# Staging-slot credits for the MoE weight stream: how the sync queue is held back from the last three `estage` slots

A Trainium2 kernel in raw Bass, reviewed for correctness before it was run.

## The reference

~~~python
import math
import jax, jax.numpy as jnp
from jax import lax
import numpy as np
D_MODEL = 1024
BATCH = 1
SEQ = 256
DEPTH = 2
CTX_LEN = 256
GRID_W = 64
N_HEADS = 8
QK_NOPE = 64
QK_ROPE = 32
QK_DIM = QK_NOPE + QK_ROPE
V_DIM = 64
Q_LORA = 384
KV_LORA = 256
ROPE_BASE = 10000.0
Q_BLOCK = 128
ATTN_W = N_HEADS * V_DIM
ATTN_SCALE = QK_DIM ** -0.5
POOL_WINDOWS = (2, 4, 8, 16)
POOL_GROUPS = 4
POOL_GC = 128
POOL_W = POOL_GROUPS * POOL_GC
FFT_GROUPS = 4
FFT_GC = 128
FFT_W = FFT_GROUPS * FFT_GC
N_BRANCH = 3
OFF_Q = 0
OFF_KV = OFF_Q + Q_LORA
OFF_KR = OFF_KV + KV_LORA
OFF_POOL = OFF_KR + QK_ROPE
OFF_FFT = OFF_POOL + POOL_W
OFF_GATE = OFF_FFT + FFT_W
IN_COLS = OFF_GATE + N_BRANCH * D_MODEL
D_FF = 2816
N_EXPERTS = 8
TOP_K = 2
D_FF_EXPERT = 2816
N_DENSE = (DEPTH + 1) // 2
N_MOE = DEPTH // 2
EPS = 1e-6
kernel_name = "hybrid_mla_pool_fourier_moe_dit"
def rmsnorm(x, g):
    xf = x.astype(jnp.float32)
    y = xf * lax.rsqrt(jnp.mean(xf * xf, axis=-1, keepdims=True) + EPS)
    return (y * g.astype(jnp.float32)).astype(x.dtype)
def modulate(h, shift, scale):
    return h * (1 + scale) + shift
def axial_rope_tables(n_rows, dtype):
    rows = jnp.repeat(jnp.arange(n_rows, dtype=jnp.float32), GRID_W)
    cols = jnp.tile(jnp.arange(GRID_W, dtype=jnp.float32), n_rows)
    half = QK_ROPE // 2
    inv = ROPE_BASE ** (-jnp.arange(0, half, 2, dtype=jnp.float32) / half)
    ang = jnp.stack([rows[:, None] * inv, cols[:, None] * inv], axis=1)
    return jnp.cos(ang).astype(dtype), jnp.sin(ang).astype(dtype)
def apply_axial_rope(x, cos, sin):
    nf = QK_ROPE // 4
    shp = x.shape
    xr = x.reshape(*shp[:-1], 2, 2, nf)
    mid = (1,) * (x.ndim - 3)
    c = cos.reshape(cos.shape[0], *mid, 2, nf)
    s = sin.reshape(sin.shape[0], *mid, 2, nf)
    x1 = xr[..., 0, :]
    x2 = xr[..., 1, :]
    out = jnp.stack([x1 * c - x2 * s, x2 * c + x1 * s], axis=-2)
    return out.reshape(shp)
def mla_queries(pq, g_q, w_uq):
    q = jnp.einsum('blr,rhd->blhd', rmsnorm(pq, g_q), w_uq)
    return q[..., :QK_NOPE], q[..., QK_NOPE:]
def mla_keys_values(pkv, g_kv, w_ukv):
    kv = jnp.einsum('blr,rhd->blhd', rmsnorm(pkv, g_kv), w_ukv)
    return kv[..., :QK_NOPE], kv[..., QK_NOPE:]
def attend(q_nope, q_rope, k_nope, k_rope, v):
    s = (jnp.einsum('bqhd,bkhd->bhqk', q_nope, k_nope)
         + jnp.einsum('bqhr,bkr->bhqk', q_rope, k_rope))
    p = jax.nn.softmax(s.astype(jnp.float32) * ATTN_SCALE, axis=-1).astype(v.dtype)
    return jnp.einsum('bhqk,bkhd->bqhd', p, v)
def blocked_attend(q_nope, q_rope, k_nope, k_rope, v):
    B, L = q_nope.shape[:2]
    nb = L // Q_BLOCK
    def to_blocks(t):
        return t.reshape(B, nb, Q_BLOCK, *t.shape[2:]).swapaxes(0, 1)
    out = lax.map(lambda qs: attend(qs[0], qs[1], k_nope, k_rope, v),
                  (to_blocks(q_nope), to_blocks(q_rope)))
    return out.swapaxes(0, 1).reshape(B, L, N_HEADS, V_DIM)
def multiscale_pool(p, w_pool, s_pool):
    B, L, _ = p.shape
    pg = p.reshape(B, L, POOL_GROUPS, POOL_GC).astype(jnp.float32)
    cs = jnp.cumsum(pg, axis=1)
    cs = jnp.concatenate([jnp.zeros_like(cs[:, :1]), cs], axis=1)
    win = jnp.array(POOL_WINDOWS, dtype=jnp.int32)
    left = win // 2
    right = win - 1 - left
    t = jnp.arange(L, dtype=jnp.int32)[:, None]
    hi = jnp.minimum(t + right + 1, L)
    lo = jnp.maximum(t - left, 0)
    g = jnp.arange(POOL_GROUPS, dtype=jnp.int32)[None, :]
    window_sum = cs[:, hi, g, :] - cs[:, lo, g, :]
    mean = window_sum / (hi - lo).astype(jnp.float32)[None, :, :, None]
    mixed = (mean - pg).astype(p.dtype)
    y = jnp.einsum('blgc,gcd->blgd', mixed, w_pool)
    return y.reshape(B, L, POOL_W) * s_pool
def fourier_mix(f):
    B, L, _ = f.shape
    fg = f.reshape(B, L, FFT_GROUPS, FFT_GC).astype(jnp.float32)
    fr = jnp.fft.fft2(fg, axes=(1, 3), norm='ortho').real
    return fr.reshape(B, L, FFT_W).astype(f.dtype)
def gated_merge(attn_out, pooled, fourier, gate_pre, w_oa, w_ob, w_oc, w_out):
    B, L = attn_out.shape[:2]
    g = jax.nn.sigmoid(gate_pre).reshape(B, L, N_BRANCH, D_MODEL)
    y = (g[:, :, 0] * (attn_out.reshape(B, L, ATTN_W) @ w_oa)
         + g[:, :, 1] * (pooled @ w_ob)
         + g[:, :, 2] * (fourier @ w_oc))
    return y @ w_out
def token_mixer(h_lat, h_ctx, w_in, b_gate, g_q, w_uq, g_kv, w_ukv, w_pool, s_pool,
                w_oa, w_ob, w_oc, w_out, cos, sin, with_ctx_out):
    p_lat = h_lat @ w_in
    q_nope, q_rope = mla_queries(p_lat[..., OFF_Q:OFF_KV], g_q, w_uq)
    q_rope = apply_axial_rope(q_rope, cos, sin)
    k_nope_l, v_l = mla_keys_values(p_lat[..., OFF_KV:OFF_KR], g_kv, w_ukv)
    k_rope_l = apply_axial_rope(p_lat[..., OFF_KR:OFF_POOL], cos, sin)
    p_ctx_kv = h_ctx @ w_in[:, OFF_KV:OFF_POOL]
    k_nope_c, v_c = mla_keys_values(p_ctx_kv[..., :KV_LORA], g_kv, w_ukv)
    k_rope_c = p_ctx_kv[..., KV_LORA:]
    k_nope = jnp.concatenate([k_nope_c, k_nope_l], axis=1)
    k_rope = jnp.concatenate([k_rope_c, k_rope_l], axis=1)
    v = jnp.concatenate([v_c, v_l], axis=1)
    attn_l = blocked_attend(q_nope, q_rope, k_nope, k_rope, v)
    pool_l = multiscale_pool(p_lat[..., OFF_POOL:OFF_FFT], w_pool, s_pool)
    fft_l = fourier_mix(p_lat[..., OFF_FFT:OFF_GATE])
    out_lat = gated_merge(attn_l, pool_l, fft_l, p_lat[..., OFF_GATE:] + b_gate,
                          w_oa, w_ob, w_oc, w_out)
    if not with_ctx_out:
        return out_lat, None
    p_ctx_q = h_ctx @ w_in[:, OFF_Q:OFF_KV]
    p_ctx_rest = h_ctx @ w_in[:, OFF_POOL:]
    qc_nope, qc_rope = mla_queries(p_ctx_q, g_q, w_uq)
    attn_c = attend(qc_nope, qc_rope, k_nope_c, k_rope_c, v_c)
    pool_c = multiscale_pool(p_ctx_rest[..., :POOL_W], w_pool, s_pool)
    fft_c = fourier_mix(p_ctx_rest[..., POOL_W:POOL_W + FFT_W])
    out_ctx = gated_merge(attn_c, pool_c, fft_c, p_ctx_rest[..., POOL_W + FFT_W:] + b_gate,
                          w_oa, w_ob, w_oc, w_out)
    return out_lat, out_ctx
def swiglu(h, w1, w3, w2):
    return (jax.nn.silu(h @ w1) * (h @ w3)) @ w2
def moe_swiglu(h, w_router, b_router, w1, w3, w2):
    logits = (h @ w_router).astype(jnp.float32) + b_router.astype(jnp.float32)
    top_v, top_i = lax.top_k(logits, TOP_K)
    top_w = jax.nn.softmax(top_v, axis=-1)
    combine = jnp.sum(jax.nn.one_hot(top_i, N_EXPERTS, dtype=jnp.float32) * top_w[..., None],
                      axis=-2).astype(h.dtype)
    out = jnp.zeros_like(h)
    for e in range(N_EXPERTS):
        out = out + combine[..., e:e + 1] * swiglu(h, w1[e], w3[e], w2[e])
    return out
def setup_inputs(seed: int = 0) -> dict:
    key = jax.random.key(seed)
    ks = iter(jax.random.split(key, 40))
    D = D_MODEL
    def nrm(shape, scale):
        return jax.random.normal(next(ks), shape, jnp.float32) * scale
    def gain(shape):
        return 1.0 + nrm(shape, 0.02)
    return {
        'x': nrm((BATCH, SEQ, D), 1.0),
        'c': nrm((BATCH, D), 1.0),
        'ctx': nrm((BATCH, CTX_LEN, D), 1.0),
        'c_ctx': nrm((D,), 1.0),
        'w_mod': nrm((DEPTH, D, 6 * D), 0.5 * D ** -0.5),
        'b_mod': nrm((DEPTH, 6 * D), 0.02),
        'g_norm1': gain((DEPTH, D)),
        'w_in': nrm((DEPTH, D, IN_COLS), D ** -0.5),
        'b_gate': nrm((DEPTH, N_BRANCH * D), 0.02),
        'g_q': gain((DEPTH, Q_LORA)),
        'w_uq': nrm((DEPTH, Q_LORA, N_HEADS, QK_DIM), Q_LORA ** -0.5),
        'g_kv': gain((DEPTH, KV_LORA)),
        'w_ukv': nrm((DEPTH, KV_LORA, N_HEADS, QK_NOPE + V_DIM), KV_LORA ** -0.5),
        'w_pool': nrm((DEPTH, POOL_GROUPS, POOL_GC, POOL_GC), POOL_GC ** -0.5),
        's_pool': 1.0 + nrm((DEPTH, POOL_W), 0.1),
        'w_oa': nrm((DEPTH, ATTN_W, D), ATTN_W ** -0.5),
        'w_ob': nrm((DEPTH, POOL_W, D), POOL_W ** -0.5),
        'w_oc': nrm((DEPTH, FFT_W, D), FFT_W ** -0.5),
        'w_out': nrm((DEPTH, D, D), D ** -0.5),
        'g_norm2': gain((DEPTH, D)),
        'ffn_w1': nrm((N_DENSE, D, D_FF), D ** -0.5),
        'ffn_w3': nrm((N_DENSE, D, D_FF), D ** -0.5),
        'ffn_w2': nrm((N_DENSE, D_FF, D), D_FF ** -0.5),
        'moe_router': nrm((N_MOE, D, N_EXPERTS), D ** -0.5),
        'moe_bias': nrm((N_MOE, N_EXPERTS), 0.01),
        'moe_w1': nrm((N_MOE, N_EXPERTS, D, D_FF_EXPERT), D ** -0.5),
        'moe_w3': nrm((N_MOE, N_EXPERTS, D, D_FF_EXPERT), D ** -0.5),
        'moe_w2': nrm((N_MOE, N_EXPERTS, D_FF_EXPERT, D), D_FF_EXPERT ** -0.5),
        'g_final': gain((D,)),
    }
def reference(x, c, ctx, c_ctx, w_mod, b_mod, g_norm1, w_in, b_gate, g_q, w_uq, g_kv, w_ukv,
              w_pool, s_pool, w_oa, w_ob, w_oc, w_out, g_norm2, ffn_w1, ffn_w3, ffn_w2,
              moe_router, moe_bias, moe_w1, moe_w3, moe_w2, g_final):
    B, L, D = x.shape
    n_ctx = ctx.shape[1]
    rows = L // GRID_W
    cos, sin = axial_rope_tables(rows, x.dtype)
    xc = ctx
    cond_lat = jax.nn.silu(c)
    cond_ctx = jax.nn.silu(c_ctx)
    for layer in range(DEPTH):
        last = layer == DEPTH - 1
        mod_l = (cond_lat @ w_mod[layer] + b_mod[layer])[:, None, :]
        sh1, sc1, gt1, sh2, sc2, gt2 = jnp.split(mod_l, 6, axis=-1)
        n_mc = 2 if last else 6
        mod_c = cond_ctx @ w_mod[layer][:, :n_mc * D] + b_mod[layer][:n_mc * D]
        mods_c = jnp.split(mod_c, n_mc)
        h_l = modulate(rmsnorm(x, g_norm1[layer]), sh1, sc1)
        h_c = modulate(rmsnorm(xc, g_norm1[layer]), mods_c[0], mods_c[1])
        out_l, out_c = token_mixer(h_l, h_c, w_in[layer], b_gate[layer], g_q[layer], w_uq[layer],
                                   g_kv[layer], w_ukv[layer], w_pool[layer], s_pool[layer],
                                   w_oa[layer], w_ob[layer], w_oc[layer], w_out[layer],
                                   cos, sin, not last)
        x = x + gt1 * out_l
        if not last:
            xc = xc + mods_c[2] * out_c
        h_l = modulate(rmsnorm(x, g_norm2[layer]), sh2, sc2)
        if last:
            h = h_l
        else:
            h_c = modulate(rmsnorm(xc, g_norm2[layer]), mods_c[3], mods_c[4])
            h = jnp.concatenate([h_c, h_l], axis=1)
        if layer % 2 == 0:
            y = swiglu(h, ffn_w1[layer // 2], ffn_w3[layer // 2], ffn_w2[layer // 2])
        else:
            y = moe_swiglu(h, moe_router[layer // 2], moe_bias[layer // 2],
                           moe_w1[layer // 2], moe_w3[layer // 2], moe_w2[layer // 2])
        if last:
            x = x + gt2 * y
        else:
            x = x + gt2 * y[:, n_ctx:]
            xc = xc + mods_c[5] * y[:, :n_ctx]
    return rmsnorm(x, g_final)
_drawn_inputs = setup_inputs
def setup_inputs(seed=0):
    import zlib
    import numpy as np
    out = dict(_drawn_inputs(seed))
    spreads = {}
    factors = {'ctx': 3.38,
     'g_norm1': 5.706,
     'b_gate': 8.0,
     'g_q': 8.0,
     'g_kv': 8.0,
     'g_norm2': 3.626,
     'moe_bias': 3.604,
     'g_final': 2.732}
    for name, (base, spread) in spreads.items():
        noise = np.random.default_rng([zlib.crc32(name.encode()), seed]).standard_normal(out[name].shape)
        drawn = base * np.exp(spread * noise) if base else spread * noise
        out[name] = __import__('jax').numpy.asarray(drawn.astype(out[name].dtype))
    for name, factor in factors.items():
        out[name] = (out[name] * factor).astype(out[name].dtype)
    return out
~~~

## The kernel before

This version failed with a semaphore race:

~~~text
SemaphoreRace: PE (I-13346) increments semaphore 124:e_used from 14 to 15 and is not ordered after SP (I-21746)'s wait for it >= 12, which can be met by DVE (I-6295) (incremented it to 14) and also by this update: on hardware the wait may pass after either.
~~~

Parts that the change does not touch are left out, as marked.

~~~python
import concourse.bass as bass
from concourse import mybir
from concourse.alu_op_type import AluOpType as ALU
ACT = mybir.ActivationFunctionType
F32 = mybir.dt.float32
F32R = mybir.dt.float32r
I32 = mybir.dt.int32
U32 = mybir.dt.uint32
AX = mybir.AxisListType.X
P = 128
D = 1024
KD = D // P
SEQ = 256
T = 2 * SEQ
DEPTH = 2
HEADS = 8
NOPE = 64
ROPE = 32
QK = NOPE + ROPE
VD = 64
Q_LORA = 384
KV_LORA = 256
KQ = Q_LORA // P
KKV = KV_LORA // P
SCALE = float(QK) ** -0.5
GROUPS = 4
PAD = 8
PW = SEQ + 2 * PAD
BRANCH_W = 512
KB = BRANCH_W // P
BRANCHES = 3
FF = 2816
NF = FF // P
EXPERTS = 8
EPS = 1e-6
MODS = 6 * KD
SPLIT_BLOCKS = 16
DIRECT_BLOCKS = 8
STAGE = 14
LATE = 3
TOK = 32
DIRECT = 3
DENSE_STAGE = 3
DENSE_SPLIT = 2
TILES = ["kv0", "kv1", "kr", "q0", "q1", "q2"] + [f"pool{g}" for g in range(GROUPS)] + [f"fft{g}" for g in range(GROUPS)]
NT = len(TILES)
FIRST_FFT = TILES.index("fft0")
LSS_AT, LVAR_AT, LRSTD_AT, LNORM_AT = 6, 7, (8, 11), (10, 12)
HALF = SEQ // 2
EVEN = HALF + 1
MERGE = [(j, b) for j in range(KD) for b in (1, 2)] + [(j, 0) for j in range(KD)]
NM = len(MERGE)
BESIDE = 2 * KD
UP_FIRST = 12
DOWN = [list(range(UP_FIRST)), list(range(UP_FIRST, NF))]
USLOTS = UP_FIRST
PAIR = 2
SLOTS = 96
PASSES = -(-SEQ // SLOTS)
LINE = 512
TILES_E = SLOTS // TOK
QUADS = P // TOK
HWS = (256, 224, 224)
CHUNKS = len(HWS)
BLOCKS = [hw // TOK for hw in HWS]
STARTS = [QUADS * sum(HWS[:c]) for c in range(CHUNKS)]
assert QUADS * sum(HWS) == FF
DOWNS = [[(0, b) for b in range(8)], [(1, b) for b in range(6)], [(1, 6)] + [(2, b) for b in range(7)]]
assert sum(DOWNS, []) == [(c, b) for c in range(CHUNKS) for b in range(BLOCKS[c])]
UNITS = CHUNKS * KD + sum(BLOCKS) // 2
MOE_UNITS = EXPERTS * UNITS
assert PAIR * UNITS % STAGE == 0 and EXPERTS % PAIR == 0
def expert_steps(x):
    at = UNITS * x - len(DOWNS[-1]) // 2 if x else 0
# ... lines 75 to 81 left out
LAST_DOWN = MOE_UNITS - len(DOWNS[-1]) // 2
# ... lines 83 to 99 left out
TOGETHER = [(("in", layer, 0), ("in", layer, 1)) for layer in range(DEPTH)] + [(("upg", 0), ("upu", 0))]
# ... lines 101 to 126 left out
EARLY_MODS = 2 * KD
GC = 512
GT = GC // P
GROUP_UNITS = KD // 2
EARLY_GROUPS = EARLY_MODS // GT
EARLY_UNITS = EARLY_GROUPS * GROUP_UNITS
TILE_W = 32
def early_tile(g, j):
    return g % 2 * KD + g // 2 * GT + j
MOD_TILES = [(0, j) for j in range(EARLY_MODS, MODS)] + [(1, j) for j in range(MODS)]
# ... lines 137 to 145 left out
MOD_FLUSH = [("in", 0, NT - 1), ("out", 0, KD - 2), ("upu", 4), ("down", 1, 3)]
# ... lines 147 to 160 left out
_ITEMS = HEADS * T // P
FIRST_LAYER = {
# ... lines 163 to 171 left out
_CHUNKS = EXPERTS * CHUNKS
FIRST_PASS = {
    "e_in": 16 * MOE_UNITS // STAGE, "e_used": MOE_UNITS,
    "et": _CHUNKS * TILES_E, "eu": _CHUNKS * TILES_E, "ehT": _CHUNKS,
    "sel": 2 * EXPERTS, "ga_full": 2 * (EXPERTS - 1), "xrow": 2 * (EXPERTS - 1), "gt_full": 2 * EXPERTS, "xg": 2 * EXPERTS,
# ... lines 177 to 211 left out
def build(nc, A):
# ... lines 213 to 339 left out
    ex = Region(phase)
    estage = ex.take("estage", [P, STAGE, 4 * 512])
    et = ex.take("et", [P, 2, TILES_E * HWS[0]])
    eu = ex.take("eu", [P, 2, TILES_E * HWS[0]])
    ehT = ex.take("ehT", [P, CHUNKS, TILES_E * HWS[0]])
    htok = Region(max(ex.at, nr.at))
    htok_hi = htok.take("htok_hi", [P, 2, D], F32R)
    htok_lo = htok.take("htok_lo", [P, 2, D], F32R)
    rt_logit = htok.take("rt_logit", [P, 2, EXPERTS])
    rt_top = htok.take("rt_top", [P, 2, 8])
# ... lines 350 to 372 left out
    ps = [nc.alloc_psum_tensor(f"ps{b}", [P, 512], F32) for b in range(8)]
# ... lines 374 to 377 left out
    def S(name):
        if name not in sems:
            sems[name] = nc.alloc_semaphore(name)
# ... lines 381 to 419 left out
    def last_used(p):
        return passed("e_used", p) + STAGE + MOE_UNITS
    def bank(tag):
        return ps[0 if tag == "fin" else 6]
# ... lines 424 to 436 left out
    EARLY_CONSTS = 6
    TABLES = 8
    FLUSH_TILES = [EARLY_MODS] + [EARLY_MODS + flush_units(i) for i in range(3)]
    assert FLUSH_TILES[0] >= 2 * KD and FLUSH_TILES[1] >= 3 * KD and FLUSH_TILES[2] >= 5 * KD and FLUSH_TILES[3] == MODS
    assert EARLY_MODS + flush_units(3) == DEPTH * MODS
    ctx_block = nc.Block()
    block = ctx_block.__enter__()
    @block.sync
    def _(sp):
        of_norm = [(ones, A["ones"]), (ident, A["ident"])]
        small = [
            (b_mod, A["b_mod"]), (gains, A["gains"]),
            (b_gate, A["b_gate"]), (s_pool, A["s_pool"]), (g_q, A["g_q"]), (g_kv, A["g_kv"]),
        ]
        tables = [
            (rope, A["rope"]), (dft_c, A["dft_c"]), (dft_l, A["dft_l"]), (inv_n, A["inv_n"]),
            (router, A["router"]), (r_bias, A["r_bias"]), (iota, A["iota"]), (before, A["before"]),
        ]
        assert len(small) == EARLY_CONSTS and len(tables) == TABLES
        def load_small(t, a):
            full = tuple(slice(None) for _ in t.shape)
            return sp.dma_start(t[full], a)
        def load_split(u):
            if u >= DENSE_STAGE:
                sp.wait_ge(S("lo_done"), u - DENSE_STAGE + 1)
            sp.dma_start(stage[:, u % DENSE_STAGE, :], A["split"][u]).then_inc(S(f"split_in{u % DENSE_STAGE}"), 16)
        load_small(cond_in, A["cond"]).then_inc(S("cond_in"), 16)
        for t, a in of_norm:
            load_small(t, a).then_inc(S("ones_in"), 16)
        for k in range(0, KD, 2):
            sp.dma_start(xT[:, k:k + 2, :], A["x"][:, k:k + 2, :]).then_inc(S(f"x_in{k // 4}"), 16)
        def early(u):
            return (mw_a, mw_b)[u // (EARLY_UNITS // 2)][:, u % (EARLY_UNITS // 2), :, :]
        for u in range(EARLY_UNITS):
            sp.dma_start(early(u), A["early"][u]).then_inc(S(f"early_in{u // GROUP_UNITS}"), 16)
            if u == GROUP_UNITS - 1:
                for t, a in small:
                    load_small(t, a).then_inc(S("consts"), 16)
            if u % GROUP_UNITS == GROUP_UNITS - 1 and u // GROUP_UNITS in (1, 2):
                load_split(u // GROUP_UNITS - 1)
        sp.dma_start(gw[:, :, :], A["cond_rows"]).then_inc(S("cond_rows1"), 16)
        def load_direct(n):
            if n >= DIRECT:
                s, v = direct_used(n - DIRECT)
                sp.wait_ge(s, v)
            sp.dma_start(dw[:, n % DIRECT, :, :], A["direct"][n]).then_inc(S(f"direct_in{n % DIRECT}"), 16)
        for at, (kind, n) in enumerate(load_order(walk, direct_at)):
            if at < 2:
                assert (kind, n) == ("s", at)
                continue
            if at == 3:
                for t, a in tables:
                    load_small(t, a).then_inc(S("tables"), 16)
            if kind == "s" and n == walk.first[("in", 1, 0)] // SPLIT_BLOCKS:
                sp.wait_ge(S("y_hi"), KD)
                for t, a in tables[1:4]:
                    load_small(t, a).then_inc(S("tables_again"), 16)
            if kind == "d":
                load_direct(n)
            else:
                load_split(n)
        def experts(p):
            with sp.Fori(0, EXPERTS // PAIR) as e2:
                v0 = e2 * (PAIR * UNITS)
                for w in range(PAIR * UNITS):
                    cols = unit_columns(PAIR * UNITS + w)
                    sp.wait_ge(S("e_used"), passed("e_used", p) + v0 + (w + 1))
                    sp.dma_start(estage[:, w % STAGE, 0:cols], A["moe"][bass.ds(v0 + w, 1), :, 0:cols].rearrange("a p n -> p (a n)"))\
                        .then_inc(S(f"e_in{w % STAGE}"), 16)
        experts(0)
        sp.wait_ge(S("most_ready"), 1)
        most_r = sp.value_load(most_i[0:1, 0:1], min_val=0, max_val=SEQ)
        with sp.If(most_r > SLOTS):
            for p in range(1, PASSES):
                experts(p)
        for name, count, k in (("out_d", 2, 2), ("out_a", 2, 0), ("out_d", 4, 6), ("out_a", 4, 4)):
            sp.wait_ge(S(name), count)
            sp.dma_start(A["out"][:, k:k + 2, :], o_fin[:, k:k + 2, :]).then_inc(S("out_written"), 16)
        sp.wait_ge(S("out_written"), 16 * 4)
    @block.scalar
    def _(act):
        split_at = [0]
        def split_hi(upto):
            while split_at[0] < min(upto, walk.units):
                u = split_at[0]
                act.wait_ge(S(f"split_in{u % DENSE_STAGE}"), 16 * (u // DENSE_STAGE + 1))
                if u >= DENSE_SPLIT:
                    act.wait_ge(S("walked"), walk.unit(u - DENSE_SPLIT))
                act.activation(whi[:, u % DENSE_SPLIT, :, :], stage[:, u % DENSE_STAGE, :].rearrange("p (b c) -> p b c", c=P), ACT.Copy)\
                    .then_inc(S("hi_done"), 1)
                split_at[0] += 1
        def square(tag, first, k):
            if tag == "n1_0":
                if k % 4 == 0:
                    act.wait_ge(S(f"x_in{k // 4}"), 16 * 2)
            elif tag == "fin":
                act.wait_ge(S("fn_add"), k + 1)
            elif tag == "n1_1":
                act.wait_ge(S("x_ffn"), KD + k + 1)
            else:
                act.wait_ge(S("x_mix"), KD * int(tag[3]) + k + 1)
            if k >= 3 and tag != "fin":
                act.wait_ge(S("norm_add"), added(tag, k - 2))
            act.activation(squares(tag)[:, square_slot(tag, k), 0:T - first], xT[:, k, first:T], ACT.Square).then_inc(S("norm_sq"), 1)
        def root(tag, first):
            n = T - first
            act.wait_ge(S("norm_var"), nth(tag) + 1)
            act.activation(std[:, 0:n // P], var[:, 0:n // P], ACT.Sqrt).then_inc(S("norm_std"), 1)
        def norm(tag, first):
            n = T - first
            if tag != "n1_0":
                root(tag, first)
            if tag == "fin":
                for n, k in enumerate((0, 1, 4, 5)):
                    act.wait_ge(S("fin_nt"), n // 2 + 1)
                    act.activation(o_fin[:, k, :], nt[:, n // 2, n % 2 * SEQ:n % 2 * SEQ + SEQ], ACT.Copy,
                                   scale=gains[:, 2 * DEPTH, k:k + 1]).then_inc(S("out_a"), 1)
                return
            i = int(tag[1]) - 1
            layer = int(tag[3])
            parts = [(s, s * SEQ - first) for s in (0, 1) if s * SEQ >= first]
            slots = KD * SEQ // n
            def hi(k):
                act.wait_ge(S("norm_hf"), scaled(tag, k))
                if shared(tag, k):
                    act.wait_ge(S("norm_hf2"), KD // 2 * nth(tag) + k // 2 + 1)
                act.activation(h_hi[:, k, first:T], hslot(k, n), ACT.Copy).then_inc(S("norm_hhi"), 1)
            if tag == "n1_0":
                act.wait_ge(S("first_coef"), 2)
            else:
                act.wait_ge(S("norm_coef"), 2 * nth(tag) + 2)
            for k in range(KD):
# ... lines 569 to 592 left out
        for layer in range(DEPTH):
# ... lines 594 to 604 left out
            for j, name in enumerate(TILES):
# ... lines 606 to 609 left out
                act.wait_ge(S("walked"), walk.tile("in", layer, j))
# ... lines 611 to 683 left out
            def gate_tanh(m):
                split_hi(walk.units_up_to("gate", layer, m) + 1)
                j, b = MERGE[m]
                act.wait_ge(S("walked"), walk.tile("gate", layer, m))
# ... lines 688 to 725 left out
            if layer == 0:
                def hidden_hi(i):
                    act.wait_ge(S("fu"), i + 1)
                    if i >= USLOTS:
                        act.wait_ge(S("walked"), walk.tile("down", 0, KD - 1))
                    act.activation(u_hi[:, i % USLOTS, :], fu[:, i % 2, :], ACT.Copy).then_inc(S("u_hi"), 1)
                for half, ks in enumerate(DOWN):
                    for i in ks:
                        split_hi(walk.units_up_to("upu", i) + 1)
                        act.wait_ge(S("walked"), walk.tile("upg", i))
# ... lines 736 to 749 left out
        def experts(p):
            used = S("e_used")
            def gathered_rows(e, x):
                for f in range(2):
# ... lines 754 to 764 left out
            def rows_hi(e, x, v0, upto):
                act.wait_ge(used, passed("e_used", p) + v0 * STAGE + (STAGE + upto))
                act.wait_ge(S("w_slot"), passed("w_slot", p) + e + x)
                act.wait_ge(S("sc_full"), passed("sc_full", p) + e * 4 + 4 * x)
# ... lines 769 to 774 left out
            def silu(c_, v0, x, c, upto):
                cc = x * CHUNKS + c
                act.wait_ge(used, passed("e_used", p) + v0 * STAGE + (STAGE + upto))
                for t in range(TILES_E):
                    act.activation(et[:, cc % 2, t * HWS[c]:(t + 1) * HWS[c]], up_bank(x, c, t)[:, 0:HWS[c]], ACT.Silu).then_inc(S("et"), 1)
# ... lines 780 to 804 left out
            else:
                with act.Fori(0, EXPERTS // PAIR - 1) as e2:
                    for x in (1, 2):
                        expert(e2 * PAIR, e2 * (PAIR * UNITS // STAGE), e2 * (PAIR * CHUNKS), x)
            expert(0, 0, 0, EXPERTS - 1)
            act.activation(warm[:, p:p + 1], ones[:, 0:1], ACT.Sqrt)
# ... lines 811 to 814 left out
        def last_rows_hi(p, tag, n):
            act.wait_ge(S("e_used"), last_used(p - 1))
            slot = w_slot[0:SLOTS, (EXPERTS - 1) % 2:(EXPERTS - 1) % 2 + 1]
            act.activation(y_rows[0:SLOTS, 0:2, 0:SEQ], ps[3][0:SLOTS, :].rearrange("p (a c) -> p a c", a=2), ACT.Copy, scale=slot)\
# ... lines 819 to 832 left out
    def _(dve):
# ... lines 834 to 901 left out
        def coefs(layer, i):
            for s in (0, 1):
                at = (3 * i + 1) * KD
                if (layer, i, s) == (1, 1, 0):
                    dve.sem_inc(S("norm_coef"), 1)
                    continue
                dve.scalar_tensor_tensor(coef[:, 2 * layer + i, s, :], mod[:, layer, s, at:at + KD], 1.0,
# ... lines 909 to 964 left out
        for layer in range(DEPTH):
# ... lines 966 to 969 left out
            for j, name in enumerate(TILES):
                split_lo(walk.units_up_to("in", layer, j) + 1)
                if name == "kr":
                    dve.wait_ge(S("walked"), walk.tile("in", layer, j))
# ... lines 974 to 1075 left out
                else:
                    added = earlier("y_add", layer) + (j if b == 2 else KD + j)
                    if added:
                        dve.wait_ge(S("y_add"), added)
                    dve.scalar_tensor_tensor(gm[:, 0:T - lc], gate[:, 0:T - lc], 1.0, o, ALU.add, ALU.mult)\
                        .then_inc(S("o_used"), 1)
                    dve.wait_ge(S("o_used"), earlier("o_used", layer) + m + 1)
                    dve.tensor_tensor(yacc[:, j, lc:T], yacc[:, j, lc:T], gm[:, 0:T - lc], ALU.add)\
                        .then_inc(S("y_add"), 1)
            def after_merge(m):
                split_lo(walk.units_up_to("gate", layer, m) + 1)
                if layer == 0 and m == BESIDE:
                    cond_rows(2)
                mod_units("gate", layer, m)
            head_rope(0)
            dve.memset(qT[32:64, 1, :], 0.0).then_inc(S("zeros"), 1)
            dve.memset(kT[32:64, 1, :], 0.0).then_inc(S("zeros"), 1)
            for n in range(len(todo) + 3):
                if n >= 3 and (n - 3) % per == per - 1:
                    head_out((n - 3) // per)
                if n < len(todo):
                    row_max(n)
                    if n % per == 0 and todo[n][0] + 1 < HEADS:
                        head_rope(todo[n][0] + 1)
                if 1 <= n <= len(todo):
                    for m, half in halves(layer, n - 1):
                        if half == 1:
                            merge(m)
                if n < len(todo):
                    normalise(n)
                if 1 <= n <= len(todo):
                    for m, half in halves(layer, n - 1):
                        if half == 1:
                            after_merge(m)
            def merged_lo(j):
                dve.wait_ge(S("y_hi"), earlier("y_hi", layer) + j + 1)
                dve.scalar_tensor_tensor(ym_lo[:, j, lc:T], yacc[:, j, lc:T], 0.5, ym_hi[:, j, lc:T], ALU.mult, ALU.subtract)\
                    .then_inc(S("y_lo"), 1)
            for m in range(BESIDE, NM):
                merge(m)
                if m == NM - 1:
                    merged_lo(m - BESIDE - 1)
                    merged_lo(m - BESIDE)
                after_merge(m)
                if BESIDE < m < NM - 1:
                    merged_lo(m - BESIDE - 1)
            for j in range(KD):
                split_lo(walk.units_up_to("out", layer, j) + 1)
                if j >= 2:
                    add_square(f"n2_{layer}", lc, j - 1)
                dve.wait_ge(S("walked"), walk.tile("out", layer, j))
                for s in streams(layer):
                    at = s * SEQ
                    ins = dve.scalar_tensor_tensor(xT[:, j, at:at + SEQ], ps[4 + j % 2][:, at - lc:at - lc + SEQ],
                                                   mod[:, layer, s, 2 * KD + j:2 * KD + j + 1],
                                                   xT[:, j, at:at + SEQ], ALU.mult, ALU.add)
                ins.then_inc(S("x_mix"), 1)
                mod_units("out", layer, j)
                if ("out", layer, j) == MOD_FLUSH[1]:
                    mods(0, FLUSH_TILES[1], FLUSH_TILES[2])
                    dve.wait_ge(S("mods"), 8)
                    coefs(0, 1)
                if layer == DEPTH - 1 and j == KD - 1:
                    dve.wait_ge(S("lo_done"), walk.units)
                    dve.sem_inc(S("e_used"), STAGE - LATE)
            norm(f"n2_{layer}", lc)
            if layer == 0:
                for half, ks in enumerate(DOWN):
                    for i in ks:
                        split_lo(walk.units_up_to("upu", i) + 1)
                        dve.wait_ge(S("ft"), i + 1)
                        dve.wait_ge(S("walked"), walk.tile("upu", i))
                        if i >= 2:
                            dve.wait_ge(S("u_hi"), i - 1)
                        dve.tensor_tensor(fu[:, i % 2, :], ft[:, i % 2, :], ps[2 + i % 2][:, :], ALU.mult).then_inc(S("fu"), 1)
                        split_lo(walk.units_up_to("upu", i) + 2)
                        dve.wait_ge(S("u_hi"), i + 1)
                        dve.tensor_tensor(u_lo[:, i % USLOTS, :], fu[:, i % 2, :], u_hi[:, i % USLOTS, :], ALU.subtract)\
                            .then_inc(S("u_lo"), 1)
                        mod_units("upu", i)
                        if ("upu", i) == MOD_FLUSH[2]:
                            mods(0, FLUSH_TILES[2], FLUSH_TILES[3])
                    for j in range(KD):
                        split_lo(walk.units_up_to("down", half, j) + 1)
                        if half == 1 and j >= 2:
                            add_square("n1_1", 0, j - 1)
                        dve.wait_ge(S("walked"), walk.tile("down", half, j))
                        if half == 1:
                            dve.wait_ge(S("x_ffn"), j + 1)
                        for s in (0, 1):
                            at = s * SEQ
                            ins = dve.scalar_tensor_tensor(xT[:, j, at:at + SEQ], ps[4 + j % 2][:, at:at + SEQ],
                                                           mod[:, 0, s, 5 * KD + j:5 * KD + j + 1],
                                                           xT[:, j, at:at + SEQ], ALU.mult, ALU.add)
                        ins.then_inc(S("x_ffn"), 1)
                        mod_units("down", half, j)
                mods(1, 0, MODS)
                dve.wait_ge(S("mods"), 12)
                coefs(1, 0)
                coefs(1, 1)
        chain = [0]
        def step(ins):
            chain[0] += 1
            ins.then_inc(S("rt_step"), 1)
            dve.wait_ge(S("rt_step"), chain[0])
        dve.wait_ge(S("lg_full"), 1)
        step(dve.tensor_tensor(rt_logit[:, :, :], ps[7][:, 0:2 * EXPERTS].rearrange("p (t e) -> p t e", t=2),
                               r_bias[:, :].unsqueeze(1).to_broadcast([P, 2, EXPERTS]), ALU.add))
        for t in range(2):
            step(dve.max(rt_top[:, t, :], rt_logit[:, t, :]))
            step(dve.max_index(rt_index[:, t, :], rt_top[:, t, :], rt_logit[:, t, :]))
        step(dve.tensor_copy(rt_indexf[:, :, :], rt_index[:, :, :]))
        step(dve.tensor_tensor(rt_one[:, :, :, :], iota[:, 0:EXPERTS].unsqueeze(1).unsqueeze(1).to_broadcast([P, 2, 2, EXPERTS]),
                               rt_indexf[:, :, 0:2].unsqueeze(3).to_broadcast([P, 2, 2, EXPERTS]), ALU.is_equal))
        dve.tensor_tensor(mask[:, :, :], rt_one[:, :, 0, :], rt_one[:, :, 1, :], ALU.add).then_inc(S("mask"), 1)
        dve.tensor_tensor(rt_w[:, :, 0:1], rt_top[:, :, 1:2], rt_top[:, :, 0:1], ALU.subtract).then_inc(S("rt_diff"), 1)
        dve.wait_ge(S("mask"), 1)
        step(dve.memset(posm[:, :, :, :], -1.0))
        dve.wait_ge(S("cnt_full"), 1)
        place = posm[:, 0, :, 0:EXPERTS]
        step(dve.scalar_tensor_tensor(place, ps[7][:, 32:48].rearrange("p (t e) -> p t e", t=2), 1.0, mask[:, :, :], ALU.add, ALU.mult))
        step(dve.tensor_scalar(place, place, 1.0, None, ALU.subtract))
        def most_of_all():
            for n in range(1, PASSES):
                step(dve.tensor_scalar(posm[:, n, :, 0:EXPERTS], place, float(n * SLOTS), None, ALU.subtract))
            dve.wait_ge(S("most_full"), 1)
            step(dve.tensor_reduce(most[:, :], ps[4][:, 0:EXPERTS], AX, ALU.max))
            dve.tensor_copy(most_i[:, :], most[:, :]).then_inc(S("most_ready"), 1)
        def combine():
# ... lines 1205 to 1213 left out
            for n, (b, q) in enumerate(((3, 3), (4, 0), (4, 3))):
                dve.tensor_copy(y_d[n * TOK:(n + 1) * TOK, :], ps[b][q * TOK:(q + 1) * TOK, :]).then_inc(done, 1)
            for n in (1, 2):
                rows = slice(n * TOK, (n + 1) * TOK)
                dve.wait_ge(done, count + n + 1)
                dve.tensor_tensor(y_d[rows, :], y_d[rows, :], ps[4][rows, :], ALU.add).then_inc(done, 1)
            dve.wait_ge(done, count + 5)
        def experts(p):
            def select(e, x):
                if x or p:
                    dve.wait_ge(S("st_full"), passed("st_full", p) + e + x)
                for t in range(2):
                    dve.tensor_scalar(sel[:, t, :], iota[:, 0:SLOTS], one_of(posm[:, p, t, :], e, x), None, ALU.is_equal).then_inc(S("sel"), 1)
            def rows_lo(e, x, used_by):
                dve.wait_ge(S("e_used"), used_by)
                part_rows(S("y_d"), passed("y_d", p) + e * 5 + 5 * (x - 1))
                slot = w_slot[0:SLOTS, (x - 1) % 2:(x - 1) % 2 + 1]
                dve.wait_ge(S("w_slot"), passed("w_slot", p) + e + x)
                at = passed("y_hi_e", p) + e * 2 + 2 * x
                dve.wait_ge(S("y_hi_e"), at - 1)
                dve.scalar_tensor_tensor(y_rows[0:SLOTS, 4:6, 0:SEQ], ps[3][0:SLOTS, :].rearrange("p (a c) -> p a c", a=2), slot,
                                         y_rows[0:SLOTS, 0:2, 0:SEQ], ALU.mult, ALU.subtract).then_inc(S("y_lo_e"), 1)
                dve.wait_ge(S("y_hi_e"), at)
                dve.scalar_tensor_tensor(y_rows[0:SLOTS, 6:8, 0:SEQ], y_d[0:SLOTS, :].rearrange("p (a c) -> p a c", a=2), slot,
                                         y_rows[0:SLOTS, 2:4, 0:SEQ], ALU.mult, ALU.subtract).then_inc(S("y_lo_e"), 1)
            def add_rows(e, x, k4):
                dve.wait_ge(S("sc_full"), passed("sc_full", p) + e * 4 + (4 * x + k4 + 1))
                for i in range(2):
                    kk = 2 * k4 + i
                    dve.scalar_tensor_tensor(xT[:, kk, SEQ:T], ps[5 + k4 % 3][:, i * SEQ:(i + 1) * SEQ],
                                             mod[:, 1, 1, 5 * KD + kk:5 * KD + kk + 1], xT[:, kk, SEQ:T],
                                             ALU.mult, ALU.add).then_inc(S("x_add"), 1)
            def gated(c_, x, c):
                cc, n = x * CHUNKS + c, HWS[c]
                for t in range(TILES_E):
                    dve.wait_ge(S("et"), passed("et", p) + c_ * TILES_E + (TILES_E * cc + t + 1))
                    cols = slice(t * n, (t + 1) * n)
                    dve.tensor_tensor(eu[:, cc % 2, cols], et[:, cc % 2, cols], up_bank(x, c, t)[:, n:2 * n], ALU.mult).then_inc(S("eu"), 1)
                dve.wait_ge(S("eu"), passed("eu", p) + c_ * TILES_E + TILES_E * (cc + 1))
                dve.transpose(ehT[:, c, 0:TILES_E * n], eu[:, cc % 2, 0:TILES_E * n]).then_inc(S("ehT"), 1)
            def expert(e, v0, c_, x):
                for w, kind, c in expert_steps(x):
                    if kind == "up":
                        if c == 1 and x >= 1:
                            for k4 in range(3):
                                add_rows(e, x, k4)
                        gated(c_, x, c)
                        if p == 0 and (x, c) == (0, 0):
                            combine()
                            dve.sem_inc(S("comb"), 1)
                        if c == 0 and x == 0:
                            select(e, x + 1)
                        if c == 1 and x >= 1:
                            add_rows(e, x, 3)
                    elif c == CHUNKS - 1:
                        rows_lo(e, x, passed("e_used", p) + v0 * STAGE + (STAGE + w + len(DOWNS[c]) // 2))
                        if x + 1 < EXPERTS:
                            select(e, x + 1)
            select(0, 0)
            if p == 0:
                most_of_all()
                for n in range(4):
                    dve.wait_ge(S("ht_full"), 4 + n + 1)
                    dve.tensor_copy(htok_lo[:, n % 2, n // 2 * 512:n // 2 * 512 + 512], ps[(4 + n) % 3][:, :]).then_inc(S("htok_lo"), 1)
                dve.sem_inc(S("e_used"), LATE)
            if p == 0:
                dve.wait_ge(S("most_ready"), 1)
                most_r.append(dve.value_load(most_i[0:1, 0:1], min_val=0, max_val=SEQ))
            expert(0, 0, 0, 0)
            if p == 0:
                for x in range(1, EXPERTS - 1):
                    expert(0, 0, 0, x)
            else:
                with dve.Fori(0, EXPERTS // PAIR - 1) as e2:
                    for x in (1, 2):
                        expert(e2 * PAIR, e2 * (PAIR * UNITS // STAGE), e2 * (PAIR * CHUNKS), x)
            expert(0, 0, 0, EXPERTS - 1)
            dve.wait_ge(S("w_slot"), passed("w_slot", p) + EXPERTS)
            if p >= 1:
                dve.wait_ge(S("e_used"), last_used(p))
        def last_rows_lo(p, tag, n):
            slot = w_slot[0:SLOTS, (EXPERTS - 1) % 2:(EXPERTS - 1) % 2 + 1]
            dve.wait_ge(S("e_used"), last_used(p - 1))
            part_rows(S(f"{tag}_yd"), 5 * n)
            dve.wait_ge(S(f"{tag}_hi"), 2 * n + 1)
            dve.scalar_tensor_tensor(y_rows[0:SLOTS, 4:6, 0:SEQ], ps[3][0:SLOTS, :].rearrange("p (a c) -> p a c", a=2), slot,
                                     y_rows[0:SLOTS, 0:2, 0:SEQ], ALU.mult, ALU.subtract).then_inc(S(f"{tag}_lo"), 1)
            dve.wait_ge(S(f"{tag}_hi"), 2 * n + 2)
            dve.scalar_tensor_tensor(y_rows[0:SLOTS, 6:8, 0:SEQ], y_d[0:SLOTS, :].rearrange("p (a c) -> p a c", a=2), slot,
                                     y_rows[0:SLOTS, 2:4, 0:SEQ], ALU.mult, ALU.subtract).then_inc(S(f"{tag}_lo"), 1)
        def last_adds(tag, n):
            for k4 in range(KD // 2):
                dve.wait_ge(S(f"{tag}_sc"), 4 * n + k4 + 1)
                for i in range(2):
                    kk = 2 * k4 + i
                    dve.scalar_tensor_tensor(xT[:, kk, SEQ:T], ps[(5, 6, 7, 1)[k4]][:, i * SEQ:(i + 1) * SEQ],
                                             mod[:, 1, 1, 5 * KD + kk:5 * KD + kk + 1], xT[:, kk, SEQ:T],
                                             ALU.mult, ALU.add).then_inc(S(f"{tag}_add"), 1)
        most_r = []
        experts(0)
        with dve.If(most_r[0] > SLOTS):
            for p in range(1, PASSES):
                last_rows_lo(p, "fx", p - 1)
                last_adds("fx", p - 1)
                experts(p)
        last_rows_lo(1, "fn", 0)
        last_adds("fn", 0)
        norm("fin", SEQ)
    @block.gpsimd
    def _(pool):
        def load_mods(first, last):
            for u in range(first, last):
                if u >= 2:
                    pool.wait_ge(S("mod_unit"), u - 1)
                pool.dma_start(gw[:, u % 2, :], A["mods"][u]).then_inc(S(f"mod_in{u % 2}"), 16)
        before_windows = flush_units(0)
        for layer in range(DEPTH):
            s0 = streams(layer)[0]
            pool.wait_ge(S("norm_hlo"), KD * nth(f"n1_{layer}") + KD)
            pool.memset(pool_in[:, :, :, :], 0.0).then_inc(S("pads"), 1)
            if layer == 0:
                pool.wait_ge(S(f"early_in{EARLY_GROUPS - 1}"), 16 * GROUP_UNITS)
                pool.wait_ge(S("crow"), 1)
            n = [0]
            def step(ins):
                n[0] += 1
                ins.then_inc(S("win"), 1)
                pool.wait_ge(S("win"), earlier("win", layer) + n[0])
            for g in range(GROUPS):
# ... lines 1343 to 1370 left out
    def _(pe):
# ... lines 1372 to 1686 left out
        def rows_by_token(fills):
            for n in fills:
                part, f, t = n // 4, n // 2 % 2, n % 2
                if n == 7:
                    pe.wait_ge(S("htok_lo"), 1)
                elif n >= 3:
                    pe.wait_ge(S("htok_hi"), n - 2)
# ... lines 1694 to 1709 left out
        def experts(p):
            used = S("e_used")
            if p >= 1:
                pe.wait_ge(S("fx_add"), KD * p)
            else:
                pe.sem_inc(S("sc_full"), 4)
            def first_gather():
                pe.wait_ge(S("sel"), passed("sel", p) + 2)
                for f in range(2):
                    if p == 0 and f == 1:
                        pe.wait_ge(S("most_ready"), 1)
                    for n, rows in enumerate((htok_hi, htok_lo)):
                        if p == 0:
                            pe.wait_ge(S(("htok_hi", "htok_lo")[n]), 2 * (f + 1))
                        for k in range(4):
                            for t in range(2):
# ... lines 1726 to 1728 left out
            def gather_rows(e, x):
# ... lines 1730 to 1734 left out
                for f in range(2):
                    for t in range(2):
                        for n, rows in enumerate((htok_hi, htok_lo)):
                            ins = pe.matmul(ps[6 + f][0:SLOTS, :], sel[:, t, :], rows[:, t, f * 512:f * 512 + 512],
                                            start=(t == 0 and n == 0), stop=(t == 1 and n == 1))
# ... lines 1740 to 1759 left out
            def landed(v0, w):
                pe.wait_ge(S(f"e_in{w % STAGE}"), passed("e_in", p) + v0 * 16 + 16 * (w // STAGE + 1))
                return estage[:, w % STAGE, :]
            def up(v0, w, x, c, kk):
                rows, n = landed(v0, w), 2 * HWS[c]
# ... lines 1765 to 1839 left out
            else:
                with pe.Fori(0, EXPERTS // PAIR - 1) as e2:
                    for x in (1, 2):
                        expert(e2 * PAIR, e2 * (PAIR * UNITS // STAGE), e2 * (PAIR * CHUNKS), x)
            expert(0, 0, 0, EXPERTS - 1)
            pe.wait_ge(S("ehT"), passed("ehT", p) + EXPERTS * CHUNKS)
# ... lines 1846 to 1877 left out
def _constants():
# ... lines 1879 to 1897 left out
    dft_l = np.concatenate([np.cos(b)[back, :EVEN], np.sin(b)[back, 1:HALF], np.tile(np.cos(np.pi * t), (HALF, 1))], axis=1) / np.sqrt(SEQ)
# ... lines 1899 to 1903 left out
    out = {
        "ones": np.ones((P, P)), "ident": np.eye(P), "iota": np.tile(np.arange(P), (P, 1)),
# ... lines 1906 to 2003 left out
def kernel(**inputs):
# ... lines 2005 to 2009 left out
    aps = {k: nc.dram_tensor(f"in_{k}", v.shape, mybir.dt.from_np(v.dtype), kind="ExternalInput").ap() for k, v in arrays.items()}
    aps["out"] = nc.dram_tensor("out_x", (P, KD, SEQ), F32, kind="ExternalOutput").ap()
# ... lines 2012 to 2016 left out
~~~

## The change

The MoE weights stream through 14 `estage` slots, and the sync queue may refill a slot only when `e_used` has counted far enough. The last three slots are also kept untouched until the normalised rows have been transposed and copied out as `htok_hi` and `htok_lo`. This version grants all 14 credits in one DVE increment, ahead of any PE increment. The late slots are held back by a direct wait on `htok_lo` in the sync queue's own program.

~~~diff
--- before.py
+++ after.py
@@ -500,8 +500,10 @@
                 v0 = e2 * (PAIR * UNITS)
                 for w in range(PAIR * UNITS):
                     cols = unit_columns(PAIR * UNITS + w)
                     sp.wait_ge(S("e_used"), passed("e_used", p) + v0 + (w + 1))
+                    if w == STAGE - LATE:
+                        sp.wait_ge(S("htok_lo"), 4)
                     sp.dma_start(estage[:, w % STAGE, 0:cols], A["moe"][bass.ds(v0 + w, 1), :, 0:cols].rearrange("a p n -> p (a n)"))\
                         .then_inc(S(f"e_in{w % STAGE}"), 16)
         experts(0)
         sp.wait_ge(S("most_ready"), 1)
@@ -1136,9 +1138,9 @@
                     dve.wait_ge(S("mods"), 8)
                     coefs(0, 1)
                 if layer == DEPTH - 1 and j == KD - 1:
                     dve.wait_ge(S("lo_done"), walk.units)
-                    dve.sem_inc(S("e_used"), STAGE - LATE)
+                    dve.sem_inc(S("e_used"), STAGE)
             norm(f"n2_{layer}", lc)
             if layer == 0:
                 for half, ks in enumerate(DOWN):
                     for i in ks:
@@ -1274,9 +1276,8 @@
                 most_of_all()
                 for n in range(4):
                     dve.wait_ge(S("ht_full"), 4 + n + 1)
                     dve.tensor_copy(htok_lo[:, n % 2, n // 2 * 512:n // 2 * 512 + 512], ps[(4 + n) % 3][:, :]).then_inc(S("htok_lo"), 1)
-                dve.sem_inc(S("e_used"), LATE)
             if p == 0:
                 dve.wait_ge(S("most_ready"), 1)
                 most_r.append(dve.value_load(most_i[0:1, 0:1], min_val=0, max_val=SEQ))
             expert(0, 0, 0, 0)
~~~

## The check

The check is the build for the chip, then a run in the instruction-level simulator with its race detector on. The run must end, and the outputs must be finite and agree with the reference within bounds. The ways it can end:

A. it passes
B. a data race: two accesses to the same memory (SBUF, PSUM or DRAM) that nothing orders, a PSUM bank conflict among them
C. a semaphore race: a wait that different increments can meet, or an increment or clear that is not ordered with a wait and can change what the wait sees
D. deadlock or hang: instructions wait on each other for ever, whether the build finds the cycle, the simulator stops, or the run times out
E. NaN or inf turns up in an output or on the way
F. wrong values: finite, but they differ from the reference by more than the check allows
G. a read of memory that was never written or still holds another tile's data, or an access out of bounds
H. the build refuses the kernel: no space, an operand or instruction that the hardware rules do not allow, or a check of the builder such as low-precision accumulation
I. the chip stops the program with an error

## The review, before the run

**`e_used`, the reported race.** The old code seeded the semaphore twice from DVE: 11 after the last `out` tile, and 3 after the `htok_lo` copies. PE adds one per unit used.

PE's first unit needs `htok_lo` and `e_in0`, but nothing made PE wait for the trailing `dve.sem_inc(S("e_used"), LATE)`. SP's wait for 12 could therefore be met by DVE (11 to 14) or by PE (11 to 12).

The new code has one seed, `dve.sem_inc(S("e_used"), STAGE)`, taking 0 to 14. PE's first increment follows `landed`, which waits for `e_in0`. That DMA is issued after SP's wait for 1, and only the DVE seed can meet that wait. So the seed precedes every PE increment, and each of SP's waits for 1 to 14 has exactly one increment that can meet it.

SP's wait for 15 (w = 14) and all later ones are met by PE alone, in program order.

One doubt is whether the detector objects merely because PE's 14-to-15 step is not ordered after SP's waits for 2 to 14. The old message argues against that. The waits for 2 to 11 stood in the same relation to PE, were met by the first DVE seed, and were not named. The first ambiguous wait, for 12, was.

**Other readers of `e_used`.** ACT `silu` and `rows_hi`, and DVE `rows_lo`, wait for `STAGE + ...` plus units used. `last_used` is `passed + STAGE + MOE_UNITS`. The seed total is still 14, so every threshold keeps its meaning. With UNITS = 24 + 11 = 35 and MOE_UNITS = 280, pass 0 ends at 294, and pass 1's first wait for 281 again allows 14 loads ahead.

**`htok_lo`.** DVE increments it four times, on copy completion, only when `p == 0`. PE waits for 1, 2 and 4; SP now waits for 4. A single in-order producer leaves no ambiguity. The new wait sits inside `Fori` at w = 11 with a constant threshold. Later trips and later passes find it already at 4.

**Slots 11 to 13.** The layout code is elided; the late gate suggests they share bytes with data the row transposes read. SP waits for `htok_lo` at 4 before it issues unit 11, and units 12 and 13 follow on SP. The fourth copy waits for `ht_full` at 8, which means all eight PE transpose fills are done. This is at least as strong as the old `sem_inc`, which carried no completion wait for the last copy. Slots 0 to 10 become available at the same point as before, since the new seed stands where the old seed of 11 stood.

**Deadlock.** The `htok_lo` copies need `ht_full`, `most_full` and the router work. PE's fills wait on `htok_hi` and `htok_lo` at 1, and none of the visible waits needs `e_in11`. The router tables are loaded before `experts(0)`. PE's first gather itself waits for `htok_lo` at 4 before any expert unit can be fed, so SP's wait closes no cycle.

**Slot reuse.** Unit w + 14 overwrites slot w after `e_used` reaches w + 15, which is PE's release of unit w. PAIR·UNITS = 70 is a multiple of 14, so slot indices stay aligned across `Fori` trips and passes.

**PSUM, shapes, numerics.** No operand, bank, shape or dtype changes. `part_rows` reads bank 3 in quadrant 3 while ACT reads partitions 0 to 95. The PSUM page of the Trainium skill says different quadrants of one bank do not collide. The DVE read of `ps[3]` partitions 0 to 95 waits for ACT through `y_hi_e`.

**Least trusted place.** The late-slot gate deserves the least trust, because the overlap it protects is not visible. The old run had already let SP past its wait for 12 when it stopped, so the loads of slots 11 to 13 were probably exercised under an equivalent order. Beyond that, the old run stopped at PE's first expert unit, so the expert phase after it has not been shown to work in this form.

Chances: A 0.80, B 0.05, C 0.06, D 0.02, E 0.01, F 0.04, G 0.01, H 0.01, I 0.00.

Forecast: A.

## The result

The version passed the check. It also gave the right result on a Trainium2 chip.

## Why

**One seed in place of two.** The failing version raised `e_used` from DVE by 11 after the last `out` tile, and by 3 after the `htok_lo` copies. Its message names PE's step from 14 to 15 and SP's wait for 12, which DVE's step to 14 could meet.

PE's first unit waits for `htok_lo` and `e_in0`, but no visible line makes PE wait for the trailing `dve.sem_inc(S("e_used"), LATE)`. If PE had stepped first, its 11 to 12 would have met the same wait. The race was therefore over which engine granted the credit.

**What orders the seed now.** `dve.sem_inc(S("e_used"), STAGE)` takes the count from 0 to 14 at once. SP's first wait is for 1, and only that step can meet it. SP then issues unit 0, its DMA raises `e_in0`, and `landed` makes PE wait for that before it uses the unit.

Seed, SP, DMA and PE are thus a chain, and PE can only count from 14 upwards. SP's waits for 1 to 14 have one possible source. The wait for 15, at w = 14, and those after it have PE alone.

No visible line orders PE's step to 15 after SP's wait for 12. The run passes all the same, which agrees with the wording of the message: what counted was that a second increment could meet the wait.

**What holds back slots 11 to 13.** The old late credits did this by value. The new line does it directly: `if w == STAGE - LATE:` then `sp.wait_ge(S("htok_lo"), 4)`. SP issues in order, so units 12 and 13 follow it too.

The four `htok_lo` increments ride on the `tensor_copy` instructions and, in the lines shown, come from DVE only. The fourth copy waits for `ht_full` at 8. Waiting for 3 would have let the loads start before the last copy was known to be done (not run).

**Totals.** The seed is still 14 in sum, so `last_used`, with its `+ STAGE + MOE_UNITS`, and the `STAGE + upto` waits keep their meaning. Had the old `LATE` increment stayed beside the new seed, the two seeds would have come to 17. SP could then have refilled a slot up to three units before PE released it, and the waits of ACT and DVE could have passed up to three units early (not run).

**No cycle.** In DVE's code the `htok_lo` copies stand before `expert(0, 0, 0, 0)`. In PE's code `first_gather` waits for `htok_lo` up to 4 itself. SP loads the router tables before `experts(0)` and waits for `most_ready` only after it. No visible step towards the fourth copy needs unit 11. In later trips and passes the semaphore already stands at 4, so the wait passes at once.

**What is not settled.** The lines that show which bytes slots 11 to 13 share with earlier data are left out, so the need for the gate is inferred from its form. A version with the single seed and no gate was not run. Nothing shown says whether the input sent more than 96 tokens to one expert, so it is open whether the passes under `If` were executed.

## On a chip

This version also gave the right result on a Trainium2 chip, but one result does not prove an order under every timing. The PSUM page of the Trainium skill says an increment on a sequencer-only instruction may fire before earlier engine work completes, while one attached to the engine instruction fires on completion. The new gate counts increments attached to the copies, as the code shows.

## The review in hindsight

The forecast was right. The deciding step was the chain in "So the seed precedes every PE increment, and each of SP's waits for 1 to 14 has exactly one increment that can meet it." That is what the old pair of seeds lacked.

The review also raised the strongest counter-argument: PE's step to 15 is still unordered with SP's earlier waits. It closed this from the old message, where the waits for 2 to 11 stood in the same relation and were not named. That is an inference about the detector from one report, and the pass agrees with it.

It then checked that the gate moved to `htok_lo` keeps the old order, that the total stays 14, and that the new wait closes no cycle. Its least trusted place, the late-slot gate, showed no fault in the simulator run or the chip run, though the bytes it protects cannot be seen.

## What to carry to other kernels

When two engines raise one credit semaphore, ask of each wait whether more than one increment could be the one that meets it; where a wait can be met either by a second grant or by an increment of the other engine that is not ordered after that grant, the detector can report a race even if the data would be safe. Where all credits are given in one step that the other engine's increments depend on, as here, check that each later condition has its own wait ahead of the loads it guards, and that this wait counts increments attached to the work it stands for, or made behind a wait or an explicit drain that covers that work. After such a change, recount the total against every threshold and check that the new wait needs nothing that stands behind it.
